# A change to a kernel

A Trainium2 kernel in Tile. Each change is traced through the code before it is run; then its result is given, and at the end why.

## The inputs

From the reference program:

~~~python
D_MODEL = 1024
BATCH = 1
SEQ = 512
DEPTH = 1
DEC_BATCH = 8
DEC_SEQ = 1
PAST_LEN = 4096
PAGE_SIZE = 128
RET_HEADS = 4
RET_DK = 128
RET_DV = 128
GDN_HEADS = 4
GDN_DK = 128
GDN_DV = 128
CONV_W = 4
D_FF = 2816
CHUNK = 64
ROPE_BASE = 10000.0
EPS = 1e-6
RET_QK = RET_HEADS * RET_DK
RET_V = RET_HEADS * RET_DV
GDN_QK = GDN_HEADS * GDN_DK
GDN_V = GDN_HEADS * GDN_DV
CONV_DIM = 2 * GDN_QK + GDN_V
SPLITS = (RET_QK, RET_QK, RET_V, RET_V, CONV_DIM, GDN_V, GDN_HEADS, GDN_HEADS, D_MODEL, D_MODEL)
D_IN = sum(SPLITS)
kernel_name = "hybrid_retention_gdn_macaron_step"
_drawn_inputs = setup_inputs
def setup_inputs(seed: int = 0) -> dict:
    key = jax.random.key(seed)
    ks = iter(jax.random.split(key, 40))
    f32 = jnp.float32
    L = DEPTH
    def nrm(shape, scale):
        return scale * jax.random.normal(next(ks), shape, f32)
    def gain(n):
        return 1.0 + nrm((L, n), 0.02)
    return {
        "x_prompt": nrm((BATCH, SEQ, D_MODEL), 1.0),
        "x_sample": nrm((DEC_BATCH, DEC_SEQ, D_MODEL), 1.0),
        "state_ret": nrm((L, DEC_BATCH, RET_HEADS, RET_DK, RET_DV), 0.1),
        "state_gdn": nrm((L, DEC_BATCH, GDN_HEADS, GDN_DK, GDN_DV), 0.1),
        "state_conv": nrm((L, DEC_BATCH, CONV_W - 1, CONV_DIM), 1.0),
        "ffn1_pre_g": gain(D_MODEL),
        "ffn1_post_g": gain(D_MODEL),
        "ffn1_w_gate": nrm((L, D_MODEL, D_FF), D_MODEL ** -0.5),
        "ffn1_w_up": nrm((L, D_MODEL, D_FF), D_MODEL ** -0.5),
        "ffn1_w_down": nrm((L, D_FF, D_MODEL), D_FF ** -0.5),
        "mix_pre_g": gain(D_MODEL),
        "mix_post_g": gain(D_MODEL),
        "w_in": nrm((L, D_MODEL, D_IN), D_MODEL ** -0.5),
        "ret_norm_g": gain(RET_V),
        "gdn_conv_w": nrm((L, CONV_W, CONV_DIM), CONV_W ** -0.5),
        "gdn_a_log": jnp.log(jax.random.uniform(next(ks), (L, GDN_HEADS), f32, 1.0, 16.0)),
        "gdn_dt_bias": nrm((L, GDN_HEADS), 0.5),
        "gdn_norm_g": gain(GDN_DV),
        "w_ret_branch": nrm((L, RET_V, D_MODEL), RET_V ** -0.5),
        "w_gdn_branch": nrm((L, GDN_V, D_MODEL), GDN_V ** -0.5),
        "w_out": nrm((L, D_MODEL, D_MODEL), D_MODEL ** -0.5),
        "ffn2_pre_g": gain(D_MODEL),
        "ffn2_post_g": gain(D_MODEL),
        "ffn2_w_gate": nrm((L, D_MODEL, D_FF), D_MODEL ** -0.5),
        "ffn2_w_up": nrm((L, D_MODEL, D_FF), D_MODEL ** -0.5),
        "ffn2_w_down": nrm((L, D_FF, D_MODEL), D_FF ** -0.5),
    }
def setup_inputs(seed=0):
    import zlib
    import numpy as np
    out = dict(_drawn_inputs(seed))
    spreads = {}
    factors = {'ffn1_post_g': 3.809,
     'mix_post_g': 10.763,
     'ret_norm_g': 19.582,
     'gdn_norm_g': 25.565,
     'ffn2_pre_g': 17.769,
     'ffn2_post_g': 34.286}
    for name, (base, spread) in spreads.items():
        noise = np.random.default_rng([zlib.crc32(name.encode()), seed]).standard_normal(out[name].shape)
        drawn = base * np.exp(spread * noise) if base else spread * noise
        out[name] = __import__('jax').numpy.asarray(drawn.astype(out[name].dtype))
    for name, factor in factors.items():
        out[name] = (out[name] * factor).astype(out[name].dtype)
    return out
~~~

## The kernel

This version passes the check below. Parts that the changes do not touch are left out, as marked.

~~~python
import numpy as np
import concourse.bass as bass
import concourse.tile as tile
from concourse import mybir
from contextlib import ExitStack
F32 = mybir.dt.float32
F32R = mybir.dt.float32r
AF = mybir.ActivationFunctionType
ALU = mybir.AluOpType
AX = mybir.AxisListType
PSUM = bass.MemoryType.PSUM
DRAM = bass.MemoryType.DRAM
P = 128
D = 1024
KD = D // P
SEQ = 512
DEC = 8
TOK = SEQ + DEC
FF = 2816
KF = FF // P
H = 4
NCH = SEQ // P
CONV_W = 4
PAST = 4096
EPS = 1e-6
DK_SCALE = 128 ** -0.5
HALVES = ((0, 256, 2, 128), (256, 264, 3, 88))
PAD = CONV_W - 1
RAW_BUFS, SPLIT_BUFS, AHEAD = 3, 4, 2
V_G1PRE, V_G1POST, V_MPRE, V_MPOST, V_G2PRE, V_G2POST = 0, 8, 16, 24, 32, 40
V_RNORM, V_GNORM, V_CONV, V_ALOG, V_DT = 48, 52, 53, 101, 105
V_COLS = 109
RQ, RK, RV, RG, CQ, CK, CV, GZ, GR, GG, GAB = range(11)
def proj_order():
    order = [(GAB, 0)]
    for group in ((CK, CQ, CV), (RQ, RK, RV), (RG,), (GZ,)):
        order += [(kind, h) for h in range(H) for kind in group]
    for kind in (GR, GG):
        order += [(kind, m) for m in range(KD)]
    return order
def units():
    out = []
    for f in (1, 2):
        for m in range(KF):
            out += [(f"gu{f}", 2 * m, 0, 8), (f"gu{f}", 2 * m + 1, 0, 8)]
        for d in range(KD):
            out += [(f"dn{f}", d, 0, 8), (f"dn{f}", d, 8, 15), (f"dn{f}", d, 15, 22)]
        if f == 1:
            n = len(proj_order()) - 2 * KD
            out += [("win", i, 0, 8) for i in range(n)]
            for i in range(n, n + 2 * KD, 2):
                out += [("win", i, 0, 8), ("win", i + 1, 0, 8), ("wbr", (i - n) // 2, 0, 8)]
            out += [("wo", m, 0, 8) for m in range(KD)]
    return out
class Kernel:
    def __init__(self, ctx, tc, a):
        self.tc, self.nc, self.a = tc, tc.nc, a
        nc = tc.nc
        pool = lambda name, **kw: ctx.enter_context(tc.tile_pool(name=name, **kw))
        self.cpool = pool("const", bufs=1)
        self.xpool = pool("resid", bufs=1)
        self.xs = pool("xs", bufs=32)
        self.big = pool("big", bufs=44)
        self.raw = pool("raw", bufs=RAW_BUFS)
        self.whl = pool("whl", bufs=SPLIT_BUFS)
        self.wk = pool("wk", bufs=2)
        self.sm = pool("small", bufs=8)
# ... lines 68 to 77 left out
        self.share_split = False
        self.now = 0
    def spawn(self, gen):
        self.tasks.append([self.now, gen])
    def tick(self):
        self.now += 1
        self.prefetch()
        for t in list(self.tasks):
            if t[0] <= self.now:
                try:
                    t[0] = self.now + (next(t[1]) or 1)
                except StopIteration:
                    self.tasks.remove(t)
    def finish(self):
        while self.tasks:
            self.tick()
    def name(self, s):
        self.n += 1
        return f"{s}_{self.n}"
    def slot(self, name, shape=(P, TOK), dt=F32):
        return self.big.tile(list(shape), dt, tag="b", name=self.name(name))
    def half(self, name, n, dt=F32):
        return self.xs.tile([P, n], dt, tag="x", name=self.name(name))
    def work(self, tag, n):
        bufs = {"t": 3, "s": 2, "u": 2}.get(tag, 1)
        return self.wk.tile([P, n], F32, tag=tag, name=self.name(tag), bufs=bufs)
    def small(self, name, shape):
        return self.sm.tile(list(shape), F32, tag="s", name=self.name(name))
    def const(self, name, shape):
        return self.cpool.tile(list(shape), F32, name=self.name(name))
    def bank(self, name):
        return self.ps.tile([P, 512], F32, tag="p", name=self.name(name))
    def dbank(self, name, n):
        return self.bank(name)[:, 0:n]
    def load_to(self, i):
        while self.raw_next < min(i, len(self.unit_list)):
            kind, m, k0, k1 = self.unit_list[self.raw_next]
            t = self.raw.tile([P, k1 - k0, P], F32, tag="raw", name=self.name("raw"))
            if self.raw_next:
                self.nc.sync.dma_start(out=t, in_=self.a[kind][m, :, k0:k1, :])
            self.loaded[self.raw_next] = t
            self.raw_next += 1
    def prefetch(self, force=False):
        free = SPLIT_BUFS + sum(1 for t in self.freed if force or t + 2 <= self.now)
        while self.split_next < min(self.use_next + self.ahead, free, len(self.unit_list)):
            j = self.split_next
# ... lines 124 to 126 left out
            hi = self.whl.tile([P, nk, P], F32R, tag="hi", name=self.name("whi"))
            lo = self.whl.tile([P, nk, P], F32R, tag="lo", name=self.name("wlo"))
            parts = [slice(z, z + 2) for z in range(0, nk, 2)] if j < 2 else [slice(0, nk)]
            eng = self.nc.gpsimd if self.share_split and j % 2 else self.nc.vector
            for ks in parts:
                self.nc.scalar.copy(hi[:, ks], t[:, ks])
                eng.tensor_tensor(lo[:, ks], t[:, ks], hi[:, ks].bitcast(F32), ALU.subtract)
            self.split_done[j] = (hi, lo)
            self.split_next += 1
            self.load_to(self.split_next + RAW_BUFS)
    def next_unit(self):
        i = self.use_next
        self.use_next += 1
        self.prefetch()
        if i not in self.split_done:
            self.prefetch(True)
        return self.split_done.pop(i)
    def passes(self, w, k, xhl, half, ps, first, last):
        hi, lo = w
        xh, xl = xhl
        mm = self.nc.tensor.matmul
        mm(ps, hi[:, k, :], xh, start=first, stop=False)
        mm(ps, hi[:, k, :], xl, start=False, stop=False)
        mm(ps, lo[:, k, :], xh, start=False, stop=last)
    def product(self, ws, xs, name, release=1):
        ps = [self.dbank(name, n) for _, n, _, _ in HALVES]
        steps = [(w, i, k) for w, ks in ws for i, k in enumerate(ks)]
        last = len(steps) - 1
        for s, (w, i, k) in enumerate(steps):
            for hf in range(2):
                self.passes(w, i, xs[hf][k], hf, ps[hf], s == 0, s == last)
            if s == last or steps[s + 1][0] is not w:
                self.freed += [self.now] * release
            self.tick()
        return ps
    def staged(self, jobs, size, xs, name, done, by_k):
        count = 0
        steps = [None] * len(jobs)
        for hf in range(2):
# ... lines 166 to 170 left out
            for j, s in order:
# ... lines 172 to 180 left out
                if hf and (last or steps[j][s + 1][0] is not w):
                    self.freed.append(self.now)
                count += 1
                if count % 2 == 0:
# ... lines 185 to 187 left out
    def rstd(self, acc, hf, scale):
# ... lines 189 to 195 left out
        r = self.small("rs", [P, pieces])
        nc.gpsimd.tensor_tensor(r[0:w], m[0:w], self.mhalf[0:w].to_broadcast([w, pieces]), ALU.pow)
        yield 4
        pb = self.bank("rb")
# ... lines 200 to 204 left out
    def split_x(self, k, hf, gcol):
        nc = self.nc
        c0, n, _, _ = HALVES[hf]
        x = self.x[k][:, c0 : c0 + n]
        g = self.vec[:, gcol + k : gcol + k + 1]
        hi = self.half("xh", n, F32R)
        lo = self.half("xl", n, F32R)
        nc.scalar.activation(hi, x, AF.Copy, scale=g)
        nc.vector.scalar_tensor_tensor(out=lo, in0=x, scalar=g, in1=hi.bitcast(F32), op0=ALU.mult, op1=ALU.subtract)
        return hi, lo
    def square_sum(self, acc, src, hf, first, eng):
        nc = self.nc
        n = HALVES[hf][1]
        if first:
            nc.scalar.activation(acc, src, AF.Square)
        else:
            sq = self.work("s", n)
            nc.scalar.activation(sq, src, AF.Square)
            eng.tensor_tensor(acc, acc, sq, ALU.add)
    def pre_rms(self, hf, r):
        nc = self.nc
        c0, n, _, _ = HALVES[hf]
        acc = self.work(f"acc{hf}", n)
        for k in range(KD):
            self.square_sum(acc, self.x[k][:, c0 : c0 + n], hf, k == 0, nc.vector if hf else nc.gpsimd)
            yield 1
        yield 3
        pb = yield from self.rstd(acc, hf, 1.0 / D)
        out = self.work(f"rb{hf}", n)
        nc.vector.tensor_copy(out, pb)
        r[hf] = out
    def first(self, gcol, hf, xs, r):
        if hf:
            yield 6
        for k in range(KD):
            xs[hf].append(self.split_x(k, hf, gcol))
            yield 1
        if hf:
            self.ahead = AHEAD
        else:
            yield 8
        yield from self.pre_rms(hf, r)
    def post(self, y, acc, hf, gnext, xs, r):
# ... lines 248 to 252 left out
        for k in range(KD + lag):
            if k < KD:
                t = self.work("t", n)
                nc.vector.tensor_tensor(t, y[hf][k], r2, ALU.mult)
                xk = self.x[k][:, c0 : c0 + n]
                nc.gpsimd.tensor_tensor(xk, xk, t, ALU.add)
                if gnext is None:
                    nc.sync.dma_start(out=self.a["yT"][:, k, c0 : c0 + n], in_=xk)
            if k >= lag and gnext is not None:
                xs[hf].append(self.split_x(k - lag, hf, gnext))
# ... lines 263 to 265 left out
    def down(self, xin, pieces, gpost, gnext, store, held):
        nc = self.nc
        y = [[], []]
        acc = [self.work(f"acc{hf}", HALVES[hf][1]) for hf in range(2)]
        xs, r = [[], []], [None, None]
        def evac(d, hf, ps):
            t = store(HALVES[hf][1])
            self.square_sum(acc[hf], ps, hf, d == 0, nc.vector)
            nc.vector.tensor_scalar(t, ps, gpost[:, d : d + 1], None, ALU.mult)
            y[hf].append(t)
            if d == KD - 1:
                self.spawn(self.post(y, acc[hf], hf, gnext, xs, r))
        def job():
            ws, k = [], 0
            for cnt in pieces:
                ws.append((self.next_unit(), range(k, k + cnt)))
                k += cnt
            return ws
        for d in range(KD - held):
            ps = self.product(job(), xin, "dn")
            for hf in range(2):
                evac(d, hf, ps[hf])
        self.staged([job] * held, sum(pieces), xin, "dn", lambda j, hf, ps: evac(KD - held + j, hf, ps), False)
        return xs, r
    def two_first(self, xs, name, by_k):
        banks = [[None, None], [None, None]]
        def done(j, hf, ps):
            banks[j][hf] = ps
        self.staged([lambda: [(self.next_unit(), range(KD))]] * 2, KD, xs, name, done, by_k)
        return banks
    def ffn(self, xs, r, gpost, gnext, by_k=True):
        nc = self.nc
        hx = [[], []]
        def hidden(pg, pu):
            while r[0] is None or r[1] is None:
                self.tick()
            hh = self.slot("hh", (P, TOK), F32R)
            hl = self.slot("hl", (P, TOK), F32R)
            for hf, (c0, n, _, _) in enumerate(HALVES):
                t = self.work("t", n)
# ... lines 306 to 312 left out
                nc.vector.tensor_tensor(hl[:, c0 : c0 + n], u, hh[:, c0 : c0 + n].bitcast(F32), ALU.subtract)
                hx[hf].append((hh[:, c0 : c0 + n], hl[:, c0 : c0 + n]))
        held = self.two_first(xs, "g", by_k)
        for m in range(1, KF):
            pg = self.product([(self.next_unit(), range(KD))], xs, "g")
            if held:
                hidden(*held)
                held = None
            pu = self.product([(self.next_unit(), range(KD))], xs, "u")
            hidden(pg, pu)
        return self.down(hx, (8, 7, 7), gpost, gnext, lambda n: self.half("y", n), 1)
    def run(self):
        nc, a = self.nc, self.a
        c = self.cpool
        warm = c.tile([P, 1], F32, name="warm")
        nc.gpsimd.memset(warm, 0.0)
        nc.scalar.activation(warm, warm, AF.Silu)
        self.vec = c.tile([P, V_COLS], F32, name="vec")
        nc.sync.dma_start(out=self.vec, in_=a["vec"])
        x = self.xpool.tile([P, KD, TOK], F32, name="x")
        self.x = [x[:, k, :] for k in range(KD)]
        self.load_to(1)
        for hf, (c0, n, _, _) in enumerate(HALVES):
            for k in range(0, KD, 4):
                ks = slice(k, k + 4)
                if hf == 0:
                    nc.sync.dma_start(out=self.loaded[0][:, ks], in_=a["gu1"][0, :, ks, :])
                nc.sync.dma_start(out=x[:, ks, c0 : c0 + n], in_=a["xT"][:, ks, c0 : c0 + n])
            self.load_to(2 + hf)
        self.cst = c.tile([P, 3, P], F32, name="cst")
        nc.sync.dma_start(out=self.cst, in_=a["cst"])
        self.ident, self.triu, self.negm = (self.cst[:, i, :] for i in range(3))
        self.ones = c.tile([P, P], F32, name="ones")
        nc.gpsimd.memset(self.ones, 1.0)
        self.eye4 = c.tile([P, 4, 32], F32, name="eye4")
        nc.sync.dma_start(out=self.eye4, in_=a["eye4"])
        self.mhalf = c.tile([P, 1], F32, name="mhalf")
        nc.gpsimd.memset(self.mhalf, -0.5)
        self.gh = c.tile([P, 16], F32, name="gh")
        nc.vector.tensor_scalar(self.gh[:, 0:8], self.vec[:, V_G1POST : V_G1POST + 8], 0.5, None, ALU.mult)
        nc.vector.tensor_scalar(self.gh[:, 8:16], self.vec[:, V_G2POST : V_G2POST + 8], 0.5, None, ALU.mult)
        xs, r = [[], []], [None, None]
        for hf in range(2):
            self.spawn(self.first(V_G1PRE, hf, xs, r))
        xs, r = self.ffn(xs, r, self.gh[:, 0:8], V_MPRE, False)
        xs, r = self.mixer(xs, r)
        self.ffn(xs, r, self.gh[:, 8:16], None)
        self.finish()
    def evac_r(self, out, ps, r, off=0):
        for hf, (c0, n, _, _) in enumerate(HALVES):
            self.nc.vector.tensor_tensor(out[:, off + c0 : off + c0 + n], ps[hf], r[hf], ALU.mult)
    def mixer(self, xs, r):
        nc, a, c = self.nc, self.a, self.cpool
        sl = self.slot
        self.r = r
        self.kcol = c.tile([P, H], F32, name="kcol")
        nc.sync.dma_start(out=self.kcol, in_=a["ret_col"])
        def positions():
            self.cos = sl("cos", (P, TOK))
            self.sin = sl("sin", (P, TOK))
            nc.sync.dma_start(out=self.cos, in_=a["rope"][:, 0, :])
            nc.sync.dma_start(out=self.sin, in_=a["rope"][:, 1, :])
            self.dT = sl("dT", (P, H, P))
            nc.sync.dma_start(out=self.dT, in_=a["ret_d"])
            self.grow = sl("grow", (P, H, P))
            nc.sync.dma_start(out=self.grow, in_=a["ret_row"])
            yield 8
            for hf, (c0, n, _, _) in enumerate(HALVES):
                for t in (self.cos, self.sin):
                    nc.gpsimd.tensor_tensor(t[:, c0 : c0 + n], t[:, c0 : c0 + n], r[hf], ALU.mult)
        self.cdec = c.tile([P, 12, CONV_W, DEC], F32, name="cdec")
        nc.sync.dma_start(out=self.cdec[:, :, 0:PAD, :], in_=a["sconv"])
        self.cprm = c.tile([P, 12, PAD], F32, name="cprm")
        self.rdec = c.tile([P, 3, H, DEC], F32, name="rdec")
        self.go, self.ro = [None] * H, [None] * H
        self.ohl, self.oparts, self.sgd = {}, {}, {}
        self.on_dec_r = c.tile([P, H, DEC], F32, name="on_dec_r")
        self.on_dec_g = c.tile([P, H, DEC], F32, name="on_dec_g")
        self.turn = [0, 0]
        self.dec_done = set()
        tiles, gate, lead = {}, {}, {}
        self.share_split = True
        def project(kind, h):
            if kind == GAB:
                lead[GAB, 0], lead[CK, 0] = self.two_first(xs, "p", True)
                return
            if (kind, h) == (CK, 0):
                return
            ps = self.product([(self.next_unit(), range(KD))], xs, "p")
            if lead:
                while r[0] is None or r[1] is None:
                    self.tick()
                self.spawn(self.gates(lead[GAB, 0]))
                tiles[CK] = self.conv(lead[CK, 0], CK, 0)
                lead.clear()
            if (kind, h) == (CK, 1):
                self.spawn(positions())
            if kind in (CQ, CK, CV):
                tiles[kind] = self.conv(ps, kind, h)
                if kind == CV:
                    self.spawn(self.gdn_head(h, tiles[CQ], tiles[CK], tiles[CV]))
                    if h == H - 1:
                        self.spawn(self.decode_gdn())
            elif kind in (RQ, RK):
                tiles[kind] = self.rope(ps, kind, h)
            elif kind == RV:
                v = sl("rv", (P, TOK))
                self.evac_r(v, ps, r)
                nc.gpsimd.tensor_copy(self.rdec[:, 2, h, :], v[:, SEQ:TOK])
                self.spawn(self.ret_head(h, tiles[RQ], tiles[RK], v))
                if h == H - 1:
                    self.spawn(self.decode_ret())
            elif kind in (RG, GZ):
                s = sl("sg", (P, TOK))
                self.evac_r(s, ps, r)
                nc.scalar.activation(s, s, AF.Silu)
                self.spawn(self.finish_head(kind, h, s))
            else:
                t = sl("gate", (P, TOK))
                self.evac_r(t, ps, r)
                nc.scalar.activation(t, t, AF.Tanh, scale=0.5)
                gate[kind, h] = t
        for kind, h in proj_order()[: -2 * KD]:
            project(kind, h)
        yx, part = [[], []], []
        for out, g in ((RG, GR), (GZ, GG)):
            for m in range(0, KD, 2):
                project(g, m)
                project(g, m + 1)
                if m == 0:
                    while any((out, h) not in self.oparts for h in range(H)) or out not in self.dec_done:
                        self.tick()
                    self.finish_decode(out)
                    ox = [[self.ohl[out, h, hf] for h in range(H)] for hf in range(2)]
                hi, lo = self.next_unit()
                for z in range(2):
                    ks = slice(z * H, (z + 1) * H)
                    ps = self.product([((hi[:, ks, :], lo[:, ks, :]), range(H))], ox, "br", z)
                    self.branch(g, m + z, gate.pop((g, m + z)), ps, part, yx)
        nc.gpsimd.dma_start(out=a["cprm"], in_=self.cprm)
        nc.gpsimd.dma_start(out=a["cdec"], in_=self.cdec[:, :, 1:CONV_W, :])
        self.share_split = False
        return self.down(yx, (8,), self.vec[:, V_MPOST : V_MPOST + 8], V_G2PRE, lambda n: self.half("m", n), 3)
    def branch(self, g, m, gate, ps, part, yx):
        nc = self.nc
        if g == GR:
            part.append(self.slot("yr", (P, TOK)))
            for hf, (c0, n, _, _) in enumerate(HALVES):
                cs = slice(c0, c0 + n)
                nc.vector.scalar_tensor_tensor(
                    out=part[m][:, cs], in0=gate[:, cs], scalar=1.0, in1=ps[hf], op0=ALU.add, op1=ALU.mult
                )
            return
        yh = self.slot("yh", (P, TOK), F32R)
        yl = self.slot("yl", (P, TOK), F32R)
        for hf, (c0, n, _, _) in enumerate(HALVES):
            cs = slice(c0, c0 + n)
            t = self.work("t", n)
            nc.vector.scalar_tensor_tensor(out=t, in0=gate[:, cs], scalar=1.0, in1=ps[hf], op0=ALU.add, op1=ALU.mult)
            nc.gpsimd.tensor_tensor(t, t, part[m][:, cs], ALU.add)
            nc.scalar.activation(yh[:, cs], t, AF.Copy, scale=0.5)
            nc.vector.scalar_tensor_tensor(
                out=yl[:, cs], in0=t, scalar=0.5, in1=yh[:, cs].bitcast(F32), op0=ALU.mult, op1=ALU.subtract
            )
            yx[hf].append((yh[:, cs], yl[:, cs]))
    def tr(self, out, in_):
        p = in_.shape[0]
        self.nc.tensor.transpose(out, in_, self.ident[0:p, 0:p])
    def gates(self, ps):
        nc, c = self.nc, self.cpool
        rows = self.slot("rows", (P, TOK))
        for hf, (c0, n, _, _) in enumerate(HALVES):
            nc.vector.tensor_tensor(rows[0:8, c0 : c0 + n], ps[hf][0:8], self.r[hf][0:8], ALU.mult)
        yield 3
        pt = self.bank("gt")
# ... lines 488 to 490 left out
        ga = c.tile([P, 5, H], F32, name="ga")
        gb = c.tile([P, 5, H], F32, name="gb")
        nc.gpsimd.memset(ga, 0.0)
        nc.gpsimd.memset(gb, 0.0)
        dt = self.vec[:, V_DT : V_DT + H]
        ptv = pt[:, 0:40].rearrange("p (c g) -> p c g", g=8)
# ... lines 497 to 512 left out
        nc.vector.tensor_tensor(t[2], t[2], t[3], ALU.add)
        nc.vector.scalar_tensor_tensor(out=t[2], in0=ga, scalar=0.0, in1=t[2], op0=ALU.max, op1=ALU.add)
        g = c.tile([P, 5, H], F32, name="gg")
        nc.vector.scalar_tensor_tensor(
# ... lines 517 to 519 left out
        beta = c.tile([P, 5, H], F32, name="beta")
# ... lines 521 to 534 left out
        self.gcol = c.tile([P, NCH, H], F32, name="gcol")
        nc.vector.tensor_copy(self.gcol, pc[:, 0:16])
        self.dgb = c.tile([P, 2, H, DEC], F32, name="dgb")
        nc.scalar.activation(self.dgb[:, 0], pc[:, 16:48], AF.Exp)
        nc.vector.tensor_copy(self.dgb[:, 1], pc[:, 48:80])
        self.neg_eg = c.tile([P, NCH, H], F32, name="neg_eg")
        nc.scalar.activation(self.neg_eg, self.gcol, AF.Exp)
        nc.vector.tensor_scalar(self.neg_eg, self.neg_eg, -1.0, None, ALU.mult)
        self.ekd = c.tile([P, NCH, H], F32, name="ekd")
    def decays(self, h):
        nc = self.nc
        pb = self.bank("gbc")
        for i in range(NCH):
            nc.tensor.matmul(
                pb[:, i * P : (i + 1) * P], self.g[:, i, h : h + 1].to_broadcast([P, P]), self.triu, start=True, stop=True
            )
        eg = self.slot("eg", (P, NCH, P))
        nc.scalar.activation(eg, pb, AF.Exp)
        dt = self.slot("DT", (P, NCH, P))
        for i in range(NCH):
            nc.vector.scalar_tensor_tensor(
                out=dt[:, i, :],
                in0=pb[:, i * P : (i + 1) * P],
                scalar=self.gcol[:, i, h : h + 1],
                in1=self.negm,
                op0=ALU.subtract,
                op1=ALU.add,
            )
        nc.scalar.activation(dt, dt, AF.Exp)
        e = self.ekd[:, :, h]
        nc.vector.tensor_tensor(e, pb.rearrange("p (c i) -> p c i", i=P)[:, :, P - 1], self.gcol[:, :, h], ALU.subtract)
        nc.scalar.activation(e, e, AF.Exp)
        return eg, dt
    def conv(self, ps, kind, h):
        nc = self.nc
        i = {CQ: 0, CK: 4, CV: 8}[kind] + h
        cin = self.slot("cin", (P, PAD + SEQ))
        nc.vector.memset(cin[:, 0:PAD], 0.0)
        for hf in range(2):
            nc.vector.tensor_tensor(
                cin[:, PAD + 256 * hf : PAD + 256 * hf + 256], ps[hf][:, 0:256], self.r[hf][:, 0:256], ALU.mult
            )
        nc.vector.tensor_tensor(self.cdec[:, i, PAD, :], ps[1][:, 256:264], self.r[1][:, 256:264], ALU.mult)
        nc.gpsimd.tensor_copy(self.cprm[:, i, :], cin[:, SEQ : SEQ + PAD])
        acc = self.slot("cv", (P, SEQ))
        w = self.vec[:, V_CONV + 4 * i : V_CONV + 4 * i + 4]
        nc.scalar.activation(acc, cin[:, 0:SEQ], AF.Copy, scale=w[:, 0:1])
        for j in range(1, CONV_W):
            nc.vector.scalar_tensor_tensor(
                out=acc, in0=cin[:, j : j + SEQ], scalar=w[:, j : j + 1], in1=acc, op0=ALU.mult, op1=ALU.add
# ... lines 585 to 587 left out
    def rope(self, ps, kind, h):
        nc = self.nc
        out = self.slot("rp", (P, TOK))
        for hf, (c0, n, _, _) in enumerate(HALVES):
            t = self.work("u", n)
            o = out[:, c0 : c0 + n]
            nc.vector.tensor_tensor(o, ps[hf], self.cos[:, c0 : c0 + n], ALU.mult)
            nc.vector.tensor_tensor(t[0:64], ps[hf][64:128], self.sin[0:64, c0 : c0 + n], ALU.mult)
            nc.vector.tensor_tensor(t[64:128], ps[hf][0:64], self.sin[64:128, c0 : c0 + n], ALU.mult)
            nc.vector.tensor_tensor(o, o, t, ALU.add)
        nc.gpsimd.tensor_copy(self.rdec[:, 0 if kind == RQ else 1, h, :], out[:, SEQ:TOK])
        return out
    def bc(self, col):
        return col.unsqueeze(2).to_broadcast([P, NCH, P])
    def transposed(self, src):
        pt = self.bank("tr")
        for i in range(NCH):
            self.tr(pt[:, i * P : (i + 1) * P], src[:, i * P : (i + 1) * P])
        return pt
    def ret_head(self, h, q, k, v):
        nc = self.nc
        gamma = 1.0 - 2.0 ** (-5.0 - h)
        kd = self.slot("kd", (P, NCH, P))
        nc.scalar.activation(kd, self.transposed(k), AF.Copy, scale=self.kcol[:, h : h + 1])
        yield 2
        sT = self.slot("sT", (P, NCH, P))
        pst = self.bank("sT")
        for i in range(NCH):
# ... lines 616 to 621 left out
        qg = q[:, 0:SEQ].rearrange("p (c i) -> p c i", i=P)
        nc.gpsimd.tensor_tensor(qg, qg, self.grow[:, h : h + 1, :].to_broadcast([P, NCH, P]), ALU.mult)
        vt = v[:, 0:SEQ].rearrange("p (c i) -> p c i", i=P)
        nc.scalar.copy(v[:, 0:SEQ], self.transposed(v))
        yield 4
        st = self.slot("st", (P, NCH, P))
        po_sb = self.slot("ro", (P, NCH, P))
        mv = self.const("mv", [P, NCH, 2])
        for i in range(NCH):
# ... lines 631 to 645 left out
            yield 3
        nc.gpsimd.dma_start(out=self.a["sretp"][h], in_=st[:, NCH - 1, :])
        var = self.small("var", [P, NCH])
        nc.vector.tensor_scalar(var, mv[:, :, 1], EPS, None, ALU.add)
        rs = self.small("rsr", [P, NCH])
        nc.gpsimd.tensor_tensor(rs, var, self.mhalf.to_broadcast([P, NCH]), ALU.pow)
        yield 4
        for i in range(NCH):
            nc.vector.tensor_scalar(
                po_sb[:, i, :], po_sb[:, i, :], mv[:, i, 0:1], rs[:, i : i + 1], ALU.subtract, ALU.mult
            )
        self.ro[h] = po_sb
    def gdn_head(self, h, q, k, v):
        nc = self.nc
        sl = self.slot
        ss = self.small("ssqk", [P, 2 * NCH])
        for src, off in ((k, NCH), (q, 0)):
            pt = self.transposed(src)
            for i in range(NCH):
                j = self.work("s", P)
                nc.scalar.activation(j, pt[:, i * P : (i + 1) * P], AF.Square, accum_out=ss[:, off + i : off + i + 1])
            yield 3
        se = self.small("se", [P, 2 * NCH])
        nc.vector.tensor_scalar(se, ss, EPS, None, ALU.add)
        rr = self.const("rr", [P, 2 * NCH])
        nc.gpsimd.tensor_tensor(rr, se, self.mhalf.to_broadcast([P, 2 * NCH]), ALU.pow)
        yield 4
        rk = rr[:, NCH : 2 * NCH]
        cols = self.const("cols", [P, 6, NCH])
        irk, brk, brk2, rkd, rqs, rq2 = (cols[:, i, :] for i in range(6))
        beta = self.beta[:, 0:NCH, h]
        tt = nc.vector.tensor_tensor
        tt(irk, se[:, NCH : 2 * NCH], rk, ALU.mult)
        tt(brk, beta, rk, ALU.mult)
        tt(brk2, brk, rk, ALU.mult)
        nc.vector.tensor_scalar(rqs, rr[:, 0:NCH], DK_SCALE, None, ALU.mult)
        nc.vector.scalar_tensor_tensor(out=rq2, in0=rqs, scalar=1.0 / P, in1=rqs, op0=ALU.mult, op1=ALU.mult)
        turn = max(self.now, self.turn[h % 2])
        self.turn[h % 2] = turn + 64
        if turn > self.now:
            yield turn - self.now
        eg, DT = self.decays(h)
        tt(rkd, rk, self.ekd[:, :, h], ALU.mult)
        yield 6
        AT = sl("AT", (P, NCH, P))
        qk = sl("qk", (P, NCH, P))
        for i in range(0, NCH, 2):
            pa = self.bank("pa")
            for z in range(2):
                ci = slice((i + z) * P, (i + z + 1) * P)
                nc.tensor.matmul(pa[:, 2 * z * P : (2 * z + 1) * P], k[:, ci], k[:, ci], start=True, stop=True)
                nc.tensor.matmul(pa[:, (2 * z + 1) * P : (2 * z + 2) * P], k[:, ci], q[:, ci], start=True, stop=True)
            for dst, col, off in ((AT, brk2, 0), (qk, rk, 1)):
                for z in range(2):
                    nc.vector.scalar_tensor_tensor(
                        out=dst[:, i + z, :],
                        in0=pa[:, (2 * z + off) * P : (2 * z + off + 1) * P],
                        scalar=col[:, i + z : i + z + 1],
                        in1=DT[:, i + z, :],
                        op0=ALU.mult,
                        op1=ALU.mult,
                    )
            yield 2
        qs = q.rearrange("p (c i) -> p c i", i=P)
        nc.gpsimd.tensor_tensor(qs, qs, eg, ALU.mult)
        egl = self.const("egl", [P, NCH])
        nc.gpsimd.tensor_copy(egl, eg[:, :, P - 1])
        out = []
        yield from self.inverse(AT, out, nc.vector if h % 2 else nc.gpsimd)
        TT = out[0]
        kd = sl("gkd", (P, NCH, P))
        pk = self.transposed(k)
        nc.vector.tensor_tensor(kd, pk.rearrange("p (c i) -> p c i", i=P), self.bc(rkd), ALU.mult)
# ... lines 719 to 722 left out
        U = AT
        S = sl("S", (P, NCH, P))
        o = sl("go", (P, NCH, P))
        so = self.const("so", [P, NCH])
        for i in range(NCH):
# ... lines 728 to 754 left out
            yield 4
        nc.gpsimd.dma_start(out=self.a["sgdnp"][h], in_=S[:, NCH - 1, :])
        m = self.small("gm", [P, NCH])
        nc.vector.tensor_tensor(m, so, rq2, ALU.mult)
        nc.vector.tensor_scalar(m, m, EPS, None, ALU.add)
        s = self.small("gs", [P, NCH])
        nc.gpsimd.tensor_tensor(s, m, self.mhalf.to_broadcast([P, NCH]), ALU.pow)
        yield 4
        nc.vector.tensor_tensor(s, s, rqs, ALU.mult)
        nc.vector.tensor_tensor(o, o, self.bc(s), ALU.mult)
        self.go[h] = o
    def inverse(self, AT, out, eng):
        nc, a = self.nc, self.a
        sl = self.slot
        NB = P // 32
        s1 = self.dram.tile([NB, NCH, 32, 32], F32, tag="s1", name=self.name("s1"), bufs=2)
        for b in range(NB):
            nc.sync.dma_start(
                out=s1[b].rearrange("c j i -> j c i"), in_=AT[b * 32 : (b + 1) * 32, :, b * 32 : (b + 1) * 32]
            )
        L = [sl("L", (P, 16, 32)) for _ in range(2)]
        flat = s1.rearrange("b c j i -> (b c) (j i)")
        for z in range(2):
            nc.sync.dma_start(
                out=L[z].rearrange("p j i -> p (j i)"),
                in_=flat[:, z * 512 : (z + 1) * 512].unsqueeze(1).to_broadcast([16, 8, 512]),
            )
        pack = sl("pack", (P, 4, P))
        T, tmp, TTc, Tc = (pack[:, i, :] for i in range(4))
        T, tmp = (t.rearrange("p (q i) -> p q i", i=32) for t in (T, tmp))
        nc.scalar.copy(T, self.eye4)
        yield 18
        for j in range(31):
            n = 31 - j
            l = L[j // 16][:, j % 16 : j % 16 + 1, j + 1 : 32].to_broadcast([P, 4, n])
            t = T[:, :, j : j + 1].to_broadcast([P, 4, n])
            eng.tensor_tensor(tmp[:, :, 0:n], l, t, ALU.mult)
            eng.tensor_tensor(T[:, :, j + 1 : 32], T[:, :, j + 1 : 32], tmp[:, :, 0:n], ALU.subtract)
            yield 1 + (j % 4 == 0)
        s2 = self.dram.tile([NB, NCH, 32, 32], F32, tag="s2", name=self.name("s2"), bufs=2)
        nc.sync.dma_start(out=s2.rearrange("b c (g q) i -> (b c g) (q i)", q=4), in_=T.rearrange("p q i -> p (q i)"))
        TTc3, Tc3 = (t.rearrange("p (c i) -> p c i", i=32) for t in (TTc, Tc))
        for b in range(NB):
            nc.sync.dma_start(out=TTc3[b * 32 : (b + 1) * 32], in_=s2[b].rearrange("c q i -> q c i"))
        TT = sl("TT", (P, NCH, P))
        nc.gpsimd.memset(TT, 0.0)
        pack2 = sl("pack2", (P, 2, NCH, 64))
        T64, V64 = pack2[0:64, 0], pack2[64:128, 1]
        nc.gpsimd.memset(T64, 0.0)
        yield 18
        nc.vector.transpose(Tc, TTc)
        yield 3
        pack3 = sl("pack3", (P, 3, P))
        V, Pn, PnT = (pack3[:, i, :] for i in range(3))
        pair = [(slice(p * 64, p * 64 + 32), slice(p * 64 + 32, p * 64 + 64)) for p in range(2)]
# ... lines 810 to 831 left out
        pV = self.bank("pV64")
        for i in range(NCH):
            nc.tensor.matmul(pV[64:128, i * 64 : (i + 1) * 64], AT[0:64, i, 64:128], T64[:, i, :], start=True, stop=True)
        nc.vector.tensor_copy(V64, pV[64:128, 0 : NCH * 64])
        yield 4
        pX = self.bank("pX64")
        for i in range(NCH):
            nc.tensor.matmul(pX[0:64, i * 64 : (i + 1) * 64], V64[:, i, :], TT[64:128, i, 64:128], start=True, stop=True)
        nc.vector.tensor_scalar(
            TT[0:64, :, 64:128], pX[0:64, 0 : NCH * 64].rearrange("p (c i) -> p c i", i=64), -1.0, None, ALU.mult
        )
        out.append(TT)
    def finish_head(self, kind, h, sg):
        nc = self.nc
        sgd = self.cpool.tile([P, DEC], F32, name=self.name("sgd"))
        nc.vector.tensor_copy(sgd, sg[:, SEQ:TOK])
        src = self.ro if kind == RG else self.go
        while src[h] is None:
            yield 1
        yield 4
        g = self.vec[:, V_RNORM + h : V_RNORM + h + 1] if kind == RG else self.vec[:, V_GNORM : V_GNORM + 1]
        pt = self.transposed(src[h].rearrange("p c i -> p (c i)"))
        hi = self.slot("oh", (P, TOK), F32R)
        lo = self.slot("ol", (P, TOK), F32R)
        f = sg[:, 0:SEQ]
        nc.vector.scalar_tensor_tensor(out=f, in0=pt, scalar=g, in1=f, op0=ALU.mult, op1=ALU.mult)
        nc.scalar.copy(hi[:, 0:SEQ], f)
        nc.vector.tensor_tensor(lo[:, 0:SEQ], f, hi[:, 0:SEQ].bitcast(F32), ALU.subtract)
        self.sgd[kind, h] = sgd
        self.oparts[kind, h] = (hi, lo, g)
        for hf, (c0, n, _, _) in enumerate(HALVES):
            self.ohl[kind, h, hf] = (hi[:, c0 : c0 + n], lo[:, c0 : c0 + n])
    def decode_conv(self):
        nc, c = self.nc, self.cpool
        acc = c.tile([P, 12, DEC], F32, name="dcv")
        tmp = c.tile([P, 12, DEC], F32, name="dct")
        w = self.vec[:, V_CONV : V_CONV + 48].rearrange("p (t j) -> p t j", j=CONV_W)
        tt = nc.gpsimd.tensor_tensor
        for j in range(CONV_W):
            wj = w[:, :, j : j + 1].to_broadcast([P, 12, DEC])
            tt(tmp if j else acc, self.cdec[:, :, j, :], wj, ALU.mult)
            if j:
                tt(acc, acc, tmp, ALU.add)
        nc.scalar.activation(acc, acc, AF.Silu)
        self.dqkv = acc
    def column_sums(self, src, n):
        ps = self.bank("cs")
        self.nc.tensor.matmul(ps[:, 0:n], self.ones, src, start=True, stop=True)
        return ps[:, 0:n]
    def rsqrt(self, src, n, scale, name, out):
        nc = self.nc
        ps = self.bank("cs")
        nc.tensor.matmul(ps[0:n, 0:1], src, self.ones[:, 0:1], start=True, stop=True)
        m = self.small(name, [P, 1])
        nc.vector.tensor_scalar(m[0:n], ps[0:n, 0:1], scale, EPS, ALU.mult, ALU.add)
        r = self.small(name, [P, 1])
        nc.gpsimd.tensor_tensor(r[0:n], m[0:n], self.mhalf[0:n], ALU.pow)
        yield 5
        pb = self.bank("cb")
        nc.tensor.matmul(pb[:, 0:n], r[0:n].to_broadcast([n, P]), self.ident[0:n, 0:n], start=True, stop=True)
        nc.vector.tensor_copy(out, pb[:, 0:n])
        yield 1
    def broadcast_rows(self, cols, name):
        nc = self.nc
        pt = self.bank("tr32")
        self.tr(pt[0:32, 0:P], cols)
        rows = self.slot(name, (32, P))
        nc.vector.tensor_copy(rows, pt[0:32, 0:P])
        d = self.dram.tile([32 * P], F32, name=self.name(name))
        nc.sync.dma_start(out=d.rearrange("(r e) -> r e", e=P), in_=rows)
        return d
    def state_update(self, rows, k, src, decay, out):
        nc = self.nc
        for i in range(8):
            h, b0 = i // 2, 4 * (i % 2)
            rb = self.slot("rb", (P, 4, P))
            nc.sync.dma_start(
                out=rb.rearrange("p b e -> p (b e)"), in_=rows[i * 512 : (i + 1) * 512].unsqueeze(0).to_broadcast([P, 512])
            )
# ... lines 911 to 914 left out
            for b in range(4):
                nc.vector.scalar_tensor_tensor(
                    out=s[:, b, :], in0=rb[:, b, :], scalar=k[:, h, b0 + b : b0 + b + 1], in1=s[:, b, :], op0=ALU.mult, op1=ALU.add
                )
            nc.gpsimd.dma_start(out=out[:, h, b0 : b0 + 4, :], in_=s)
    def load_state(self, src, i):
        h, b0 = i // 2, 4 * (i % 2)
        s = self.slot("sd", (P, 4, P))
        self.nc.sync.dma_start(out=s, in_=src[:, h, b0 : b0 + 4, :])
        return s
    def state_products(self, src, rhs, n):
        nc = self.nc
        acc = self.cpool.tile([P, 32 * n], F32, name=self.name("sp"))
# ... lines 928 to 936 left out
        self.prod = acc
    def decode_ret(self):
        nc, c = self.nc, self.cpool
        q, k, v = (self.rdec[:, i] for i in range(3))
        ks = c.tile([P, H, DEC], F32, name="rks")
        nc.vector.tensor_scalar(ks, k, DK_SCALE, None, ALU.mult)
        qk = self.const("rqk", [P, 32])
        nc.vector.tensor_tensor(qk, q, ks, ALU.mult)
        yield from self.state_products(self.a["sret"], lambda h, b: q[:, h, b : b + 1], 1)
        acc = self.prod
        t = c.tile([P, H, DEC], F32, name="rdo")
        nc.vector.tensor_tensor(t, v, self.column_sums(qk, 32), ALU.mult)
        for h in range(H):
            nc.vector.scalar_tensor_tensor(
                out=t[:, h, :], in0=acc[:, h * 8 : h * 8 + 8], scalar=1.0 - 2.0 ** (-5.0 - h), in1=t[:, h, :], op0=ALU.mult, op1=ALU.add
            )
        yield 3
        pm = self.column_sums(t, 32)
        nc.vector.scalar_tensor_tensor(out=t, in0=pm, scalar=-1.0 / P, in1=t, op0=ALU.mult, op1=ALU.add)
        sq = self.small("rsq", [P, 32])
        nc.vector.tensor_tensor(sq, t, t, ALU.mult)
        yield 3
        rs = self.const("rdr", [P, 32])
        yield from self.rsqrt(sq, 32, 1.0 / P, "rdm", rs)
        nc.vector.tensor_tensor(self.on_dec_r, t, rs, ALU.mult)
        self.dec_done.add(RG)
        rows = self.broadcast_rows(v.rearrange("p h b -> p (h b)"), "vrow")
        yield 6
        def decay(s, h, b0):
            nc.scalar.mul(s, s, 1.0 - 2.0 ** (-5.0 - h))
        yield from self.state_update(rows, ks, self.a["sret"], decay, self.a["srets"])
    def decode_gdn(self):
        nc, c = self.nc, self.cpool
        yield 20
        acc = c.tile([P, 12, DEC], F32, name="dcv")
        tmp = c.tile([P, 12, DEC], F32, name="dct")
        w = self.vec[:, V_CONV : V_CONV + 48].rearrange("p (t j) -> p t j", j=CONV_W)
        tt = nc.vector.tensor_tensor
        for j in range(CONV_W):
            wj = w[:, :, j : j + 1].to_broadcast([P, 12, DEC])
            tt(tmp if j else acc, self.cdec[:, :, j, :], wj, ALU.mult)
            if j:
                tt(acc, acc, tmp, ALU.add)
        nc.scalar.activation(acc, acc, AF.Silu)
        q, k, v = (acc[:, 4 * i : 4 * i + 4, :] for i in range(3))
        sq = self.small("gsq", [P, 64])
        tt(sq, acc[:, 0:8, :], acc[:, 0:8, :], ALU.mult)
        yield 6
        rs = self.const("gdr", [P, 64])
        yield from self.rsqrt(sq, 64, 1.0, "gdm", rs)
        kq = c.tile([P, H, DEC, 2], F32, name="gkq")
        rs4 = rs.rearrange("p (t h b) -> p t h b", t=2, b=DEC)
        kn = c.tile([P, H, DEC], F32, name="gkn")
        tt(kn, k, rs4[:, 1], ALU.mult)
        nc.vector.tensor_copy(kq[:, :, :, 0], kn)
        nc.vector.scalar_tensor_tensor(out=kq[:, :, :, 1], in0=q, scalar=DK_SCALE, in1=rs4[:, 0], op0=ALU.mult, op1=ALU.mult)
        qk = self.const("gqk", [P, H, DEC])
        tt(qk, kn, kq[:, :, :, 1], ALU.mult)
        yield from self.state_products(self.a["sgdn"], lambda h, b: kq[:, h, b, :], 2)
        pm2 = self.prod.rearrange("p (h b t) -> p h b t", b=DEC, t=2)
        pqk = self.column_sums(qk, 32)
        eg, beta = self.dgb[:, 0], self.dgb[:, 1]
        u = c.tile([P, H, DEC], F32, name="gu")
        tt(u, pm2[:, :, :, 0], eg, ALU.mult)
        tt(u, v, u, ALU.subtract)
        tt(u, u, beta, ALU.mult)
        o = c.tile([P, H, DEC], F32, name="gdo")
        tt(o, pm2[:, :, :, 1], eg, ALU.mult)
        t = self.small("gt", [P, H, DEC])
        tt(t, u, pqk.rearrange("p (h b) -> p h b", b=DEC), ALU.mult)
        tt(o, o, t, ALU.add)
        sq = self.small("gosq", [P, H, DEC])
        tt(sq, o, o, ALU.mult)
        yield 4
        rs = self.const("gor", [P, 32])
        yield from self.rsqrt(sq.rearrange("p h b -> p (h b)"), 32, 1.0 / P, "gom", rs)
        tt(self.on_dec_g, o, rs, ALU.mult)
        self.dec_done.add(GZ)
        rows = self.broadcast_rows(u.rearrange("p h b -> p (h b)"), "urow")
        yield 6
        def decay(s, h, b0):
            for b in range(4):
                nc.scalar.activation(s[:, b, :], s[:, b, :], AF.Copy, scale=eg[:, h, b0 + b : b0 + b + 1])
        yield from self.state_update(rows, kn, self.a["sgdn"], decay, self.a["sgdns"])
    def finish_decode(self, kind):
        nc = self.nc
        on = self.on_dec_r if kind == RG else self.on_dec_g
        if True:
            for h in range(H):
                hi, lo, g = self.oparts[kind, h]
                f = self.small("df", [P, DEC])
                nc.vector.scalar_tensor_tensor(out=f, in0=on[:, h, :], scalar=g, in1=self.sgd[kind, h], op0=ALU.mult, op1=ALU.mult)
                nc.scalar.copy(hi[:, SEQ:TOK], f)
                nc.vector.tensor_tensor(lo[:, SEQ:TOK], f, hi[:, SEQ:TOK].bitcast(F32), ALU.subtract)
INS = {}
def layouts(i):
# ... lines 1033 to 1037 left out
    def col_tiles(w):
        return w.reshape(w.shape[0] // P, P, w.shape[1] // P, P).transpose(2, 1, 0, 3)
# ... lines 1040 to 1059 left out
    out["vec"] = asc(
        np.concatenate(
            [cols(i[n][0]) for n in ("ffn1_pre_g", "ffn1_post_g", "mix_pre_g", "mix_post_g", "ffn2_pre_g", "ffn2_post_g")]
            + [cols(i["ret_norm_g"][0]), cols(i["gdn_norm_g"][0])]
            + [i["gdn_conv_w"][0].reshape(CONV_W, 12, P).transpose(2, 1, 0).reshape(P, 48)]
            + [rep(i["gdn_a_log"][0]), rep(i["gdn_dt_bias"][0])],
            1,
# ... lines 1067 to 1084 left out
    g = np.arange(P)[:, None, None] % 8
    out["eye4"] = asc((np.arange(32)[None, None, :] == g * 4 + np.arange(4)[None, :, None]).astype(f))
    return out
OUTS = {
    "yT": (P, KD, TOK),
    "sretp": (H, P, P),
    "sgdnp": (H, P, P),
    "cprm": (P, 12, PAD),
    "srets": (P, H, DEC, P),
    "sgdns": (P, H, DEC, P),
    "cdec": (P, 12, PAD, DEC),
}
def kernel(**inputs):
# ... lines 1098 to 1102 left out
    for k, v in arrays.items():
        a[k] = nc.dram_tensor(f"{k}_in", v.shape, mybir.dt.from_np(v.dtype), kind="ExternalInput").ap()
    for k, s in OUTS.items():
        a[k] = nc.dram_tensor(f"{k}_out", s, F32, kind="ExternalOutput").ap()
# ... lines 1107 to 1112 left out
    return (
# ... lines 1114 to 1116 left out
        o["sgdnp"][None, None],
        np.ascontiguousarray(o["cprm"].transpose(2, 1, 0).reshape(PAD, 1536))[None, None],
        np.ascontiguousarray(o["srets"].transpose(2, 1, 0, 3))[None],
        np.ascontiguousarray(o["sgdns"].transpose(2, 1, 0, 3))[None],
        np.ascontiguousarray(o["cdec"].transpose(3, 2, 1, 0).reshape(DEC, PAD, 1536))[None],
    )
~~~

## The check

Each version is built for the chip and then run in the instruction-level simulator with its race detector on. The run must end, and the outputs must be finite and agree with the reference within bounds. A version can fail by a data race, a semaphore race, a deadlock, NaN or inf, wrong values, a read of memory that it has not written, or a refusal by the build. The simulator fills memory that was never written with NaN and refuses most reads of bytes that still belong to an earlier tile. Tile gives a tile its slot at its first write; tiles of one tag take their slots in the order in which the code first writes them, while other ready work may be reordered; a deadlock over slots is found when the kernel is built.

## Change 1, to the kernel above

~~~diff
--- before.py
+++ after.py
@@ -26,7 +26,7 @@
 DK_SCALE = 128 ** -0.5
 HALVES = ((0, 256, 2, 128), (256, 264, 3, 88))
 PAD = CONV_W - 1
-RAW_BUFS, SPLIT_BUFS, AHEAD = 3, 4, 2
+RAW_BUFS, SPLIT_BUFS, AHEAD = 2, 5, 2
 V_G1PRE, V_G1POST, V_MPRE, V_MPOST, V_G2PRE, V_G2POST = 0, 8, 16, 24, 32, 40
 V_RNORM, V_GNORM, V_CONV, V_ALOG, V_DT = 48, 52, 53, 101, 105
 V_COLS = 109
@@ -344,8 +344,6 @@
         self.ident, self.triu, self.negm = (self.cst[:, i, :] for i in range(3))
         self.ones = c.tile([P, P], F32, name="ones")
         nc.gpsimd.memset(self.ones, 1.0)
-        self.eye4 = c.tile([P, 4, 32], F32, name="eye4")
-        nc.sync.dma_start(out=self.eye4, in_=a["eye4"])
         self.mhalf = c.tile([P, 1], F32, name="mhalf")
         nc.gpsimd.memset(self.mhalf, -0.5)
         self.gh = c.tile([P, 16], F32, name="gh")
@@ -380,7 +378,9 @@
             for hf, (c0, n, _, _) in enumerate(HALVES):
                 for t in (self.cos, self.sin):
                     nc.gpsimd.tensor_tensor(t[:, c0 : c0 + n], t[:, c0 : c0 + n], r[hf], ALU.mult)
-        self.cdec = c.tile([P, 12, CONV_W, DEC], F32, name="cdec")
+        self.cdec = sl("cdec", (P, 12, CONV_W, DEC))
+        self.eye4 = sl("eye4", (P, 4, 32))
+        nc.sync.dma_start(out=self.eye4, in_=a["eye4"])
         nc.sync.dma_start(out=self.cdec[:, :, 0:PAD, :], in_=a["sconv"])
         self.cprm = c.tile([P, 12, PAD], F32, name="cprm")
         self.rdec = c.tile([P, 3, H, DEC], F32, name="rdec")
@@ -863,8 +863,8 @@
             self.ohl[kind, h, hf] = (hi[:, c0 : c0 + n], lo[:, c0 : c0 + n])
     def decode_conv(self):
         nc, c = self.nc, self.cpool
-        acc = c.tile([P, 12, DEC], F32, name="dcv")
-        tmp = c.tile([P, 12, DEC], F32, name="dct")
+        both = self.slot("dcv", (P, 2, 12, DEC))
+        acc, tmp = both[:, 0], both[:, 1]
         w = self.vec[:, V_CONV : V_CONV + 48].rearrange("p (t j) -> p t j", j=CONV_W)
         tt = nc.gpsimd.tensor_tensor
         for j in range(CONV_W):
@@ -968,8 +968,8 @@
     def decode_gdn(self):
         nc, c = self.nc, self.cpool
         yield 20
-        acc = c.tile([P, 12, DEC], F32, name="dcv")
-        tmp = c.tile([P, 12, DEC], F32, name="dct")
+        both = self.slot("dcv", (P, 2, 12, DEC))
+        acc, tmp = both[:, 0], both[:, 1]
         w = self.vec[:, V_CONV : V_CONV + 48].rearrange("p (t j) -> p t j", j=CONV_W)
         tt = nc.vector.tensor_tensor
         for j in range(CONV_W):
~~~

### Trace

1. The diff, hunk by hunk.
- Hunk 1: `RAW_BUFS` 3 to 2 (tag "raw", 8·128·4 = 4096 B a slot); `SPLIT_BUFS` 4 to 5 (tags "hi" and "lo", 4096 B each).
- Hunk 2: `eye4` leaves the const pool in `run`, with its sync DMA.
- Hunk 3: `cdec` becomes a slot of tag "b" (1536 B), `eye4` likewise (512 B); the `eye4` DMA now precedes the `sconv` DMA in `mixer`.
- Hunk 4: `decode_conv` gets one slot `both` for `acc` and `tmp`.
- Hunk 5: the same in `decode_gdn`. No PSUM bank is touched, and semaphores are Tile's.

2. Does raw with 2 slots survive the startup? `load_to(1)`, then `load_to(2)` and `load_to(3)` create raw 0, 1 and 2 before any split is traced. Raw 2 takes the slot of raw 0, so its DMA waits for `scalar.copy(hi...)` and the subtract of unit 0. Those need raw 0 (two DMAs traced earlier) and the first hi/lo slots. Both halves of `x` and `vec` are also loaded ahead of raw 2. Only `cst` and other later loads sit behind it on the sync queue, and the unit 0 split reads none of them. The wait is finite.

3. Steady state: after split j, `load_to(self.split_next + RAW_BUFS)` with split_next = j+1 loads up to unit j+2, which reuses the slot of unit j, just split. After j=0 the target is 3, already reached; after j=1 unit 3 takes unit 1's slot; at a middle j=50 unit 52 takes unit 50's. At the end `min(i, len(self.unit_list))` stops it. Unit j is loaded before split j, since the previous target was j+2.

4. Splits: the `free` bound starts at 5 and grows with `freed`. In the mixer's `down`, three held one-unit jobs need 3 pairs, and `ahead` 2 can use 2 more. An FFN `down` job holds three units, and `two_first` two. One more pair only loosens this bound. The bodies of `staged` and `prefetch` are partly left out; the printed bounds match the pool sizes.

5. Does SBUF still fit? Change: raw −4096, hi/lo +8192, const −(1536+512+384+384) = −2816; net +1280 B. Visible pools after, per partition: x 16640, xs 32·1056 = 33792, big 44·2080 = 91520, raw 8192, whl 40960, wk 7·1056+4160 = 11552, small 8·256 = 2048; sum 204704.
The Trainium skill puts the usable size at about 208 KiB, which leaves about 8,100.
Visible const tiles, rounded to 32 B:
- `warm` to `on_dec_*`: 32+448+1536+512+32+64+32+160+384+256 = 3456.
- gates: 4·96+64+256+64+64 = 832.
- heads: 128+128+384+128+128 = 896; `sgd` 256.
- decode: 384 for the sums, 512 for retention, 1152 for GDN.
Together 7488 B, so about 600 B remain for tiles in left-out lines. That total cannot be completed here. It is tight, with no visible overflow.

6. Do the new slots enlarge tag "b"? The largest is 520·4 = 2080 B; `cdec` 1536, `eye4` 512 and `both` 2·12·8·4 = 768 are smaller. No growth.

7. Can the `eye4` DMA deadlock at the mixer's start? FFN 1 makes 22 `hh` and 22 `hl`, 44 slots, all read through `down`. The DMA must wait for a release by the last `down` matmuls. Their weights come from `next_unit` calls made before `mixer`, so their sync DMAs precede `eye4`. The evacuation writes xs tiles ("y"), not tag "b". The sync queue may stall, with the next weights behind it, but nothing `down` needs lies behind it.

8. Are all bytes written before they are read? `sconv` fills `cdec[:, :, 0:PAD, :]`; `conv` writes `self.cdec[:, i, PAD, :]` for all 12 i. `decode_gdn` is spawned after `conv` for (CV, 3), the last, so j=3 reads written columns. The output DMA reads 1:4, also written. `eye4` is 4·32 wide, filled wholly, and its printed reader `nc.scalar.copy(T, self.eye4)` comes in `inverse`, after the first head is spawned.

9. `both`: j=0 writes `acc`, j=1 writes `tmp` before `tt(acc, acc, tmp, ALU.add)`. The views are disjoint and keep shape (P, 12, 8), so `acc[:, 0:8, :]` and the q, k, v slices hold. VectorE with two SBUF inputs starting at partition 0 is legal. The last read of v is `tt(u, v, u, ALU.subtract)`, before `dec_done.add(GZ)`. `decode_conv` has no printed caller.

10. Do three more slots make tag "b" cycle? `cdec` can be released after the convs, the decode reads and its output DMA, none of which needs a new slot once `both` exists. `eye4` is held until the fourth `inverse` has its `pack`. Around tick 135 the tiles truly waiting for later slots are about 8 each for heads 0, 1 and 2, about 5 for head 3, 4 for cos/sin/dT/grow, 3 for the first retention head, `eye4`, `both` and one or two `sd`: near 40 of 44. Once `S` and `go` are allocated, a head appears to drain without further slots, though part of its loop is left out. The estimate is rough because `gdn_head` and `state_products` are partly hidden.

11. Later phases: the GG loop holds 8 `yr`, 8 `oh`/`ol` of GZ, up to 16 `yh`/`yl`, 2 gates and a few state tiles, about 38 at most. FFN 2 needs all 44 again. The `cdec` DMA `nc.gpsimd.dma_start(out=a["cdec"], ...)` is traced before it and depends on nothing in FFN 2, so that slot comes back.

12. Weighing: no ordering, value or initialisation fault was found. The riskiest new access is the long-held `cdec` slot in a 44-slot ring that FFN 2 fills completely; the output DMA traced before `down` closes it. The leftover risks are the tight SBUF total (H) and slot pressure in the mixer (D). The forecast is a pass.

Verdict before the run: it passes the check (chance of passing: 77 in 100).

### Result

The version deadlocked.

~~~text
DeadlockException: Deadlock detected!
Tile st_1002_6911 (needed by I-6917, InstTensorCopy from kernel.py::641) is waiting for a slot of tag 'b' of pool 'big' (bufs=44); all of that tag's slots are held by AT_742_5214, AT_789_5513, AT_867_6069, AT_922_6446, L_875_6134, L_939_6540, L_940_6541, S_960_6655, TT_855_6017, TT_909_6380, cdec_598_4507, cos_726_5097, cv_683_4858, cv_685_4870, cv_700_4978, cv_720_5077, cv_736_5194, cv_752_5300, cv_772_5399, cv_783_5491, cv_799_5607, cv_819_5718, cv_827_5808, cv_834_5902, dT_728_5101, dcv_885_6221, gkd_943_6566, go_961_6656, grow_729_5103, kd_977_6747, pack2_910_6382, pack_876_6137, pack_941_ [cut]
Tile raw_1023_7053 (needed by I-7054, InstDMACopy from kernel.py::117) is waiting for a slot of tag 'raw' of pool 'raw' (bufs=2); all of that tag's slots are held by raw_972_6723, raw_997_6891.
If the tiles on a line above must be live at the same time, raise bufs= for their tag or give some of them another tag.
  line 1107, in kernel: with tile.TileContext(nc) as tc, ExitStack() as ctx:
~~~

## Trying a fix

`st_1002` needs a "b" slot and all 44 are held. The printed part of its list, cut at the end, names 33, including `cdec_598` and `dcv_885`, two tiles that change 1 moved from const, and all twelve `cv`. No `eye4` stands at its sorted place, and `pack_941` exists, so it has likely drained. `cdec` lives until the output DMA, `both` until `tt(u, v, u, ALU.subtract)`. Without those two, 42 are held, which leaves room for `st` and its `ro`. The `raw_1023` line names the two raw slots; it likely follows from the same blockage. This repair frees both "b" slots without refilling const: `acc0` and `acc1` are idle here, and the old convolution columns need a slot only briefly. The uncalled `decode_conv`, with the same slot, goes too.

~~~diff
--- before.py
+++ after.py
@@ -379,8 +379,6 @@
                 for t in (self.cos, self.sin):
                     nc.gpsimd.tensor_tensor(t[:, c0 : c0 + n], t[:, c0 : c0 + n], r[hf], ALU.mult)
-        self.cdec = sl("cdec", (P, 12, CONV_W, DEC))
         self.eye4 = sl("eye4", (P, 4, 32))
         nc.sync.dma_start(out=self.eye4, in_=a["eye4"])
-        nc.sync.dma_start(out=self.cdec[:, :, 0:PAD, :], in_=a["sconv"])
         self.cprm = c.tile([P, 12, PAD], F32, name="cprm")
         self.rdec = c.tile([P, 3, H, DEC], F32, name="rdec")
@@ -403,4 +401,5 @@
                 while r[0] is None or r[1] is None:
                     self.tick()
+                self.cnew = self.work("acc1", 12 * DEC).rearrange("p (t b) -> p t b", b=DEC)
                 self.spawn(self.gates(lead[GAB, 0]))
                 tiles[CK] = self.conv(lead[CK, 0], CK, 0)
@@ -451,5 +450,5 @@
                     self.branch(g, m + z, gate.pop((g, m + z)), ps, part, yx)
         nc.gpsimd.dma_start(out=a["cprm"], in_=self.cprm)
-        nc.gpsimd.dma_start(out=a["cdec"], in_=self.cdec[:, :, 1:CONV_W, :])
+        nc.gpsimd.dma_start(out=a["cdec"][:, :, PAD - 1, :], in_=self.cnew)
         self.share_split = False
         return self.down(yx, (8,), self.vec[:, V_MPOST : V_MPOST + 8], V_G2PRE, lambda n: self.half("m", n), 3)
@@ -575,5 +574,5 @@
                 cin[:, PAD + 256 * hf : PAD + 256 * hf + 256], ps[hf][:, 0:256], self.r[hf][:, 0:256], ALU.mult
             )
-        nc.vector.tensor_tensor(self.cdec[:, i, PAD, :], ps[1][:, 256:264], self.r[1][:, 256:264], ALU.mult)
+        nc.vector.tensor_tensor(self.cnew[:, i, :], ps[1][:, 256:264], self.r[1][:, 256:264], ALU.mult)
         nc.gpsimd.tensor_copy(self.cprm[:, i, :], cin[:, SEQ : SEQ + PAD])
         acc = self.slot("cv", (P, SEQ))
@@ -862,17 +861,4 @@
         for hf, (c0, n, _, _) in enumerate(HALVES):
             self.ohl[kind, h, hf] = (hi[:, c0 : c0 + n], lo[:, c0 : c0 + n])
-    def decode_conv(self):
-        nc, c = self.nc, self.cpool
-        both = self.slot("dcv", (P, 2, 12, DEC))
-        acc, tmp = both[:, 0], both[:, 1]
-        w = self.vec[:, V_CONV : V_CONV + 48].rearrange("p (t j) -> p t j", j=CONV_W)
-        tt = nc.gpsimd.tensor_tensor
-        for j in range(CONV_W):
-            wj = w[:, :, j : j + 1].to_broadcast([P, 12, DEC])
-            tt(tmp if j else acc, self.cdec[:, :, j, :], wj, ALU.mult)
-            if j:
-                tt(acc, acc, tmp, ALU.add)
-        nc.scalar.activation(acc, acc, AF.Silu)
-        self.dqkv = acc
     def column_sums(self, src, n):
         ps = self.bank("cs")
@@ -968,6 +954,9 @@
     def decode_gdn(self):
         nc, c = self.nc, self.cpool
+        old = self.slot("cold", (P, 12, PAD, DEC))
+        nc.sync.dma_start(out=old, in_=self.a["sconv"])
+        nc.gpsimd.dma_start(out=self.a["cdec"][:, :, 0 : PAD - 1, :], in_=old[:, :, 1:PAD, :])
         yield 20
-        both = self.slot("dcv", (P, 2, 12, DEC))
+        both = self.work("acc0", 24 * DEC).rearrange("p (z t b) -> p z t b", z=2, b=DEC)
         acc, tmp = both[:, 0], both[:, 1]
         w = self.vec[:, V_CONV : V_CONV + 48].rearrange("p (t j) -> p t j", j=CONV_W)
@@ -975,5 +964,5 @@
         for j in range(CONV_W):
             wj = w[:, :, j : j + 1].to_broadcast([P, 12, DEC])
-            tt(tmp if j else acc, self.cdec[:, :, j, :], wj, ALU.mult)
+            tt(tmp if j else acc, self.cnew if j == PAD else old[:, :, j, :], wj, ALU.mult)
             if j:
                 tt(acc, acc, tmp, ALU.add)
~~~

At `st` neither the old columns nor `both` should hold a "b" slot. Earlier, `old` replaces `cdec`, so that count does not rise. `cnew` takes 96 of 264 columns of `acc1` and `both` 192 of 256 of `acc0`, so no pool grows. Both follow the setting of `r` and drain by code before `down`. The risks are a left-out user of these tags or of `self.cdec`, the tight SBUF total, and a hidden wait on the two raw slots. Chance of passing: 77 in 100.

The patched version passed the check.

The run confirms that freeing both "b" slots is enough, and that two raw slots suffice; no run tested `cdec` or `both` alone, and the patched version was not run on a chip. The patch cures the fault for the check. "`acc0` and `acc1` are idle here" rested partly on left-out lines. Given up are the single `cdec` tile and some overlap: the mixer's `down` accumulators now wait for the last reads of `cnew` and `both`.

## Why change 1 failed

Tile gives a slot at the first write and takes it back after the last use, and tiles of one tag are first written in code order. A tile whose last reader needs the blocked tile, or a slot that comes after it in that order, therefore cannot give way to it. `both` is read last after `state_products`, which the retention heads' slots can hold up. The output DMA of `cdec` reads only columns already written and is traced after the blocked work, and the message still lists `cdec_598` as held. Before the change the const pool gave these tiles their own space, so their long lives took nothing from the ring.

On a chip. The build stops while the instructions are being ordered, so no program exists and nothing reaches a chip.

The trace in hindsight. Step 10 failed: "near 40 of 44" rested on rough counts. Its terms add up to 39 or 40 without `cdec`, which the same step had left to live until its output DMA. It gave the first retention head 3 slots, but by its `st` a retention head has allocated two `rp`, `rv`, `kd` and `sT`, and then needs `st` and `ro`. It gave head 3 about 5, yet three `cv`, an `AT`, `L_939`, `L_940` and `pack_941` make seven.

It also said that `cdec`'s output DMA needs no new slot. That DMA is traced after the gate loops, which themselves take tag "b" slots, and the message lists `cdec_598` as still held, so here `cdec` spans the peak. Step 11 looked at this DMA only against FFN 2. Step 12 repeated that the DMA closes the risk, and so forecast a pass. The patched version has neither `cdec` nor `both` in the ring, and `eye4` stays in it.

The timing was printed. A projection is 8 ticks, so `ret_head` 0 is spawned 96 ticks after `gdn_head` 0. That head waits 10 ticks to its turn, 10 more to `inverse`, and 75 in that method's three largest printed waits. Its remaining waits come on top, so it is still alive.

To carry over. When long-lived tiles move from a const pool into a shared ring, count the live slots at the busiest tick from the yields. Hold each moved tile until its last traced reader, output DMAs included.
